# A change to a kernel

A Trainium2 kernel in raw Bass. Each change is traced through the code before it is run; then its result is given, and at the end why.

## The inputs

From the reference program:

~~~python
D_MODEL = 1024
BATCH = 1
SEQ = 512
DEPTH = 1
MLA_HEADS = 8
MLA_NOPE = 64
MLA_ROPE = 32
MLA_V = 64
MLA_Q_LORA = 512
MLA_KV_LORA = 256
DIL_HEADS = 8
DIL_HEAD_DIM = 64
DIL_PATTERNS = ((128, 1), (512, 4), (2048, 16))
DIL_WIDTH = DIL_HEADS * DIL_HEAD_DIM
MIX_WIDTH = MLA_HEADS * MLA_V + DIL_WIDTH
IN_COLS = MLA_Q_LORA + MLA_KV_LORA + MLA_ROPE + 3 * DIL_WIDTH
SPLITS = (MLA_Q_LORA,
          MLA_Q_LORA + MLA_KV_LORA,
          MLA_Q_LORA + MLA_KV_LORA + MLA_ROPE,
          MLA_Q_LORA + MLA_KV_LORA + MLA_ROPE + DIL_WIDTH,
          MLA_Q_LORA + MLA_KV_LORA + MLA_ROPE + 2 * DIL_WIDTH)
D_FF = 2816
CONV_WIDTH = 3
ROPE_THETA = 10000.0
EPS = 1e-6
Q_BLOCK = 128
NEG_INF = -1e30
N_META = 16
SSM_WIDTH = 1024
SSM_GROUP = 16
SSM_GROUPS = SSM_WIDTH // SSM_GROUP
SSM_STATE = 64
DT_MIN = 1e-3
DT_MAX = 1e-1
HGRN_WIDTH = 1024
HGRN_HEAD_DIM = 128
HGRN_HEADS = HGRN_WIDTH // HGRN_HEAD_DIM
HGRN_CHUNK = 16
_drawn_inputs = setup_inputs
def setup_inputs(seed=0):
    out = dict(first_inputs(seed))
    for name, value in second_inputs(seed + 1).items():
        if name != "x":
            out[name + "_2"] = value
    return out
def setup_inputs(seed=0):
    import zlib
    import numpy as np
    out = dict(_drawn_inputs(seed))
    spreads = {}
    factors = {'g_mix_norm': 8.0,
     'g_q_lat': 8.0,
     'g_kv_lat': 8.0,
     'g_mla_q_nope': 8.0,
     'g_mla_q_pe': 8.0,
     'g_mla_k_nope': 8.0,
     'g_mla_k_pe': 8.0,
     'g_dil_q': 8.0,
     'g_dil_k': 8.0,
     'g_ffn_norm': 2.914,
     'b_conv': 7.138,
     'mix_norm_g_2': 3.794,
     'ssm_lambda_re_2': 64.0,
     'ssm_lambda_im_2': 26.2,
     'ssm_log_dt_2': 27.784,
     'ssm_b_re_2': 36.216,
     'ssm_b_im_2': 36.768,
     'ssm_c_re_2': 37.024,
     'ssm_c_im_2': 36.824,
     'hgrn_norm_g_2': 26.353,
     'ffn_norm_g_2': 12.32,
     'conv_b_2': 25.539,
     'final_norm_g_2': 8.117}
    for name, (base, spread) in spreads.items():
        noise = np.random.default_rng([zlib.crc32(name.encode()), seed]).standard_normal(out[name].shape)
        drawn = base * np.exp(spread * noise) if base else spread * noise
        out[name] = __import__('jax').numpy.asarray(drawn.astype(out[name].dtype))
    for name, factor in factors.items():
        out[name] = (out[name] * factor).astype(out[name].dtype)
    return out
~~~

## The kernel

This version passes the check below. Parts that the changes do not touch are left out, as marked.

~~~python
from contextlib import ExitStack
import numpy as np
import concourse.bass as bass
from concourse import mybir
ALU = mybir.AluOpType
ACT = mybir.ActivationFunctionType
F32 = mybir.dt.float32
F32R = mybir.dt.float32r
I32 = mybir.dt.int32
P = 128
D = 1024
KD = D // P
META = 16
SEQ = 512
T1, T2 = SEQ, META + SEQ
HT2 = T2 // 2
QB = SEQ // P
# ... lines 18 to 28 left out
HD = 64
RD = 32
# ... lines 31 to 35 left out
UNIT = 1024
NST, NHL = 2, 4
# ... lines 38 to 55 left out
def host_constants():
    p = np.arange(P)
    ident = np.eye(P)
    ones = np.ones((P, P))
# ... lines 60 to 129 left out
        self.w_load = []
        for n, (kind, i, d) in enumerate(self.loads):
# ... lines 132 to 170 left out
def emit(nc, A, out):
    plan = make_plan()
    plan.close()
    ctx = ExitStack()
    with ctx:
        def sem(name):
            return ctx.enter_context(nc.semaphore(name))
        base = -(-nc.sbuf_base // 64) * 64
        end = nc.sbuf_usable_end
        def at(name, shape, off, dt=F32):
            n = 4 * int(np.prod(shape[1:]))
            assert base + off + n <= end, (name, base + off + n - end)
            return nc.alloc_sbuf_tensor_at(name, shape, dt, offset=base + off)
# ... lines 184 to 186 left out
        mod = at("mod", [P, 48], o + 2048)
        gsc = at("gsc", [P, 4, 8], o + 2240)
        csil = at("csil", [P, 8], o + 2368)
        small = at("small", [P, 64], o + 2400)
        o += 3072
        stage = [at(f"stage{i}", [P, UNIT], o + 4096 * i) for i in range(NST)]
        o += 4096 * NST
        whi = [at(f"whi{i}", [P, UNIT], o + 4096 * i, F32R) for i in range(NHL)]
        o += 4096 * NHL
        wlo = [at(f"wlo{i}", [P, UNIT], o + 4096 * i, F32R) for i in range(NHL)]
        o += 4096 * NHL
        xT = at("xT", [P, KD, T2], o)
        o += 4 * KD * T2
        NZU = 3
        ZUO = o
        zu = at("zu", [P, NZU, T2], o)
        o += 4 * NZU * T2
# ... lines 204 to 207 left out
        rs = at("rs", [P, T2], o)
        o += 4 * T2
        ZREG = o
        zhi = at("zhi", [P, KD, T2], o, F32R)
        zlo = at("zlo", [P, KD, T2], o + 4 * KD * T2, F32R)
        mhi = at("mhi", [P, KD, T1], ZREG, F32R)
        mlo = at("mlo", [P, KD, T1], ZREG + 16384, F32R)
        o += 8 * KD * T2
        FREE = o
# ... lines 217 to 223 stand in the diff
        prow = at("prow", [P, NBLK, P], ZREG)
# ... lines 225 to 231 stand in the diff
        pb = at("pb", [P, 4, 2, T1], LAT)
        PT = at("PT", [P, 2, 2, T1], LAT + 16384)
        TAB = LAT + 24576
        tab = at("tab", [P, 4, T1], TAB)
        acol = [at(f"acol{i}", [P, 2, 256], TAB + 8192 + 2048 * i) for i in range(2)]
# ... lines 237 to 242 stand in the diff
        wide_ring = ring[1] + [at(f"ring1{2 + i}", [P, D], TAB + 4096 * i) for i in range(2)]
        ghi = [at(f"ghi{i}", [P, 8, T2], FREE + 16896 * i, F32R) for i in range(2)]
        glo = [at(f"glo{i}", [P, 8, T2], FREE + 33792 + 16896 * i, F32R) for i in range(2)]
        ub = at("ub", [P, 2, 2 + T2], FREE + 67584)
        cv = at("cv", [P, 2, 2, T2], FREE + 67584 + 4256)
        R8 = 4 * KD * T2
        row = 4 * T2
        U5 = at("U5", [P, SG, NC5], FREE)
        Y5 = at("Y5", [P, SG, NC5], FREE)
        S5 = at("S5", [P, PAIRS, 2, NC5 + 1], FREE + R8)
        MC = FREE + R8 + 4 * PAIRS * 2 * (NC5 + 1)
        uD = [at(f"uD{i}", [P, LC, NC5], MC + row * i) for i in range(4)]
        WC = [at(f"WC{i}", [P, BP, 2, (LC + 1) * SH], MC + 4608 * i) for i in range(2)]
        TT = [at("TT0", [P, 2 * BP, P], MC + 9216), at("TT1", [P, 2 * BP, P], SQO)]
        tw = at("tw", [P, BP, (LC + 1) * SH], MC + 13312)
        MD = FREE + 50688
# ... lines 259 to 314 left out
        ps = ctx.enter_context(nc.psum_tensor("ps", [P, 8, 512], F32))
        def const(name, rows=P, n=P):
            return cst[0:rows, CONST[name]:CONST[name] + n]
        def col(name, k=0, rows=slice(0, P)):
            return par[rows, ROW[name] + k:ROW[name] + k + 1]
# ... lines 320 to 336 left out
        act_setup, dve_setup = sem("act_setup"), sem("dve_setup")
        ring_in = [sem(f"ring_in{i}") for i in range(RING)]
        landed = [sem(f"landed{i}") for i in range(NST)]
        hi_done, split_done = sem("hi_done"), sem("split_done")
# ... lines 341 to 347 stand in the diff
        a_link, v_link, p_link = sem("a_link"), sem("v_link"), sem("p_link")
        tab_ready, tab_done = sem("tab_ready"), sem("tab_done")
        gsq_done, gstat_mm, grs_done = sem("gsq_done"), sem("gstat_mm"), sem("grs_done")
        grot_mm, gcos_done, gsin_done, ghead_done = (sem("grot_mm"), sem("gcos_done"),
# ... lines 352 to 393 left out
        class Chain:
            def __init__(self, eng, sm):
                self.eng, self.sm, self.n, self.add = eng, sm, 0, None
            def __call__(self, ins):
                ins.then_inc(self.sm, 1)
# ... lines 399 to 451 left out
        def square(n, i):
            if n == 3:
                return sq3[:, i, :]
            T = T1 if n == 6 else T2
# ... lines 456 to 458 left out
        GROUPS = [
# ... lines 460 to 463 left out
            dict(tiles=[8, 9, 10, 11], gain=["gqn"] * 4, ones="b64", w=64, rot=False),
        ]
        RAW = {}
        for name, n, t0, g, i0 in (("ql", 4, 14, -2, 0), ("kvl", 2, 12, -1, 0), ("dq", 4, 0, 0, 0), ("dk", 4, 4, 1, 0),
                                   ("qp", 2, 16, 2, 0), ("kpe", 1, 18, 2, 2), ("kn", 4, 12, 3, 0), ("qn01", 2, 8, 4, 0),
                                   ("qn23", 2, 10, 4, 2)):
            for j in range(n):
                RAW[plan.job0[name] + j] = (t0 + j, g, i0 + j)
# ... lines 472 to 474 left out
        J, U = plan.job0, plan.unit0
        SCAN_STEPS = NC5 - 2
        TS2 = [0, P, 2 * P, 3 * P, T2 - P]
        STEPS = [(kind, hp, i) for kind in ("dil", "mla") for hp in range(HEADS // 2) for i in range(QB)]
        NS = len(STEPS)
        def ring_slot(a):
            g = a // KD
# ... lines 482 to 487 stand in the diff
            c = base + 2 * (t % 4) + r
            return small[:, c:c + 1]
        FFNS = [dict(T=T1, up="w_up", down="w_down", cw="cw", cb="cb", key="b1", g2=40),
# ... lines 491 to 537 left out
        def stage_free(eng, n, i=None, step=4):
            if n < NST:
                return
            eng.wait_ge(split_done, plus(plan.loads[n - NST][1] + 1, i, step))
        def load_unit(eng, n, views):
            stage_free(eng, n)
            for part, src in views:
                eng.dma_start(part(stage[n % NST]), src).then_inc(landed[n % NST], 16)
# ... lines 546 to 552 left out
        def stream_rest(eng, n0, count, view):
# ... lines 554 to 556 left out
            with eng.Fori(0, count // 4 - 1) as i:
                for j in range(4):
                    n = n0 + j
                    eng.wait_ge(split_done, i * 4 + (plan.loads[n + 4 - NST][1] + 1))
                    src = view(i, j + 4)
                    k, c = src.shape[1], src.shape[2]
                    eng.dma_start(stage[n % NST][:, 0:k * c].rearrange("p (k c) -> p k c", k=k), src)\
                       .then_inc(landed[n % NST], 16)
        def ffn_loads(eng, f):
            up, down = kpn(A[f["up"]][0]), kpn(A[f["down"]][0])
            for kind, c, n in FFN_ORDER:
                n0 = plan.w_load[U[f["key"] + kind + str(c)]]
                if f["g2"] is None and (kind, c) == ("down", 2):
                    eng.wait_ge(marks, plan.full[J[f["key"] + "up2"] + 11])
# ... lines 571 to 581 left out
        def _(sp):
            sp.dma_start(cst[:, 0:3 * P], A["consts"][:, 0:3 * P]).then_inc(s_cst, 16)
            for t in range(QB):
                sp.dma_start(xrow[:, t, :], A["x"][0, t * P:(t + 1) * P, :]).then_inc(s_xin, 16)
# ... lines 586 to 687 left out
            sp.wait_ge(s_out, 16 * QB)
        @block.scalar
        def _(act):
            link = Chain(act, a_link)
            def split_hi(u, i=None, step=4):
                slot, value = plan.landed[plan.w_load[u]]
                act.wait_ge(landed[slot], plus(value, i, 16 * step // NST))
                if u >= NHL:
                    act.wait_ge(marks, plus(plan.free[u - NHL], i, step))
                act.activation(whi[u % NHL][:], stage[slot][:], ACT.Copy).then_inc(hi_done, 1)
            def square_tile(n, j):
# ... lines 699 to 701 left out
                T = T1 if n in (3, 6) else T2
                act.activation(square(n, 1 + j % 2 if j else 0), tok(xT, j, T), ACT.Square).then_inc(sq_done, 1)
# ... lines 704 to 715 left out
            def exp_half(n, h):
                c = half(n, h)
                act.wait_ge(rln_done, 2 * (n - 3) + h + 1)
                act.activation(rs[:, c], rs[:, c], ACT.Exp, scale=-0.5).then_inc(rs_done, 1)
            def z_half(n, h, k):
                s, u = NORMS[n], nbase[n] + KD * h + k
                act.wait_ge(zu_done, u + 1)
                act.activation(s["hi"](k)[:, half(n, h)], z_slot(n, u), ACT.Identity,
                               bias=s["shift"](k) if s["shift"] else 0.0).then_inc(zhi_done, 1)
            def norm(n):
# ... lines 726 to 731 left out
                for k in range(KD):
# ... lines 733 to 735 left out
                    elif k == 5:
# ... lines 737 to 739 left out
            act.dma_start(crows[:, :], A["c"][0].rearrange("(k p) -> k p", p=P)).then_inc(s_c, 16)
            for name, src, k in PARAMS:
                flat = A[src].rearrange("a b c -> (a b c)" if len(A[src].shape) == 3 else
                                        "a b -> (a b)" if len(A[src].shape) == 2 else "a -> a")
                v, r0, done = flat.rearrange("(r c) -> r c", c=P), ROW[name], 0
                while done < k:
                    b, p0 = divmod(r0 + done, P)
# ... lines 747 to 762 stand in the diff
                for u in plan.ahead(J[name] + j):
                    split_hi(u)
            def z_high(n, k):
                s, b = NORMS[n], nbase[n]
                act.wait_ge(zu_done, b + k + 1)
                act.activation(s["hi"](k), zu[:, (b + k) % NZU, 0:s["T"]], ACT.Identity,
                               bias=s["shift"](k) if s["shift"] else 0.0).then_inc(zhi_done, 1)
# ... lines 770 to 783 stand in the diff
            split_hi(3)
            z_first(2)
            z_first(3)
            def raw(name, j, split=True):
# ... lines 788 to 791 left out
                act.wait_ge(marks, plan.full[job])
# ... lines 793 to 795 left out
                if i == 0:
                    if g in (0, 1):
                        act.wait_ge(stat_mm, sbase[g + 2])
                    elif g >= 2:
                        act.wait_ge(ghead_done, g - 1)
                act.activation(sqg[g % 2][:, i, :], src, ACT.Square).then_inc(sq_done if g < 0 else gsq_done, 1)
                if g < 0:
                    act.activation(HT[:, t, :], src, ACT.Copy).then_inc(emptied[job % 2], 1)
                else:
                    gain = GROUPS[g]["gain"][i]
                    act.activation(HT[:, t, :], src, ACT.Identity, scale=col(gain), bias=0.0).then_inc(emptied[job % 2], 1)
            def lat_scale(n):
                s = NORMS[n]
                act.wait_ge(stat_mm, sbase[n + 1])
                act.wait_ge(zu_done, nbase[n])
                link(act.activation(rs[:, 0:T1], ps[:, 3 + n, :], ACT.Ln, scale=1.0 / (s["K"] * P), bias=small[:, 0:1]))
                act.activation(rs[:, 0:T1], rs[:, 0:T1], ACT.Exp, scale=-0.5).then_inc(rs_done, 1)
# ... lines 813 to 818 left out
            def group_exp(g):
                n = len(GROUPS[g]["tiles"])
                act.wait_ge(gln_done, g + 1)
                act.activation(sqg[g % 2][:, 0:n, :], sqg[g % 2][:, 0:n, :], ACT.Exp, scale=-0.5).then_inc(grs_done, 1)
# ... lines 823 to 862 left out
            def value_out(name, j, V):
# ... lines 864 to 866 left out
                act.wait_ge(marks, plan.full[n])
                act.activation(V[:, j, :], acc(n, T1), ACT.Copy).then_inc(emptied[n % 2], 1)
# ... lines 869 to 881 left out
            for t in range(NS + 5):
# ... lines 883 to 886 left out
                if 3 <= t < NS + 3:
# ... lines 888 to 892 left out
                    act.activation(PT[:, q % 2, 0, 0:w], ps[:, 4, 0:w], ACT.Copy).then_inc(at_pt[0], 1)
                if t < NS:
                    exps(t, 1)
                if t >= 7 and t % QB == 3:
                    m = (t - 7) // QB
                    act.wait_ge(at_o, QB * m + QB)
                    act.activation(mhi[:, (m + 4) % 8, :], ps[:, 6 + m % 2, :], ACT.Copy).then_inc(mixhi, 1)
# ... lines 900 to 936 left out
            def up_job(f, c, job0, pair0, i, j):
                T, job = f["T"], job0 + j
                act.wait_ge(marks, plus(plan.full[job], i, 4))
# ... lines 940 to 944 left out
                act.activation(wide(ub[:, j % 2, 2:2 + T], T), acc(job, T), ACT.Copy).then_inc(emptied[job % 2], 1)
                if j % 2:
# ... lines 947 to 950 left out
                    if c == 2:
                        act.wait_ge(marks, plan.full[J[f["key"] + "down0"] + 7])
                    elif f["key"] != "b1":
                        act.wait_ge(marks, plan.full[J["b1down2"] + 7])
                    act.activation(ghi[c % 2][:, bass.ds(i * 2 + q, 1), 0:T].rearrange("p a t -> p (a t)"),
                                   cv[:, q, 1, 0:T], ACT.Copy).then_inc(ghi_done, 1)
            def ssm_step():
                act.wait_ge(s5_vec, 1)
                act.activation(v5[:, 2, :], v5[:, 2, :], ACT.Exp).then_inc(s5_exp, 1)
# ... lines 960 to 974 left out
            def u_job(j):
# ... lines 976 to 979 left out
                for b in range(2):
                    ins = act.activation(uD[j % 4][:, :, b * NC5 // 2:(b + 1) * NC5 // 2],
# ... lines 982 to 993 left out
            def value_job(c, j):
                n = J["i%d" % c] + j
                act.wait_ge(marks, plan.full[n])
                act.activation(Vt[:, j, c * 256:(c + 1) * 256], ps[:, 2 * (n % 2), 0:256], ACT.Copy)\
                   .then_inc(emptied[n % 2], 1)
            def k_evac(b):
# ... lines 1000 to 1002 left out
                act.activation(K16[b % 2][:, :, :].rearrange("p (q r) k -> p r q k", r=2),
                               ps[0:SH, 6:8, :].rearrange("p r (q k) -> p r q k", k=P), ACT.Copy).then_inc(k_out, 1)
# ... lines 1005 to 1027 left out
            for b in range(NB5):
                act.wait_ge(y_mm, b + 1)
                act.activation(Y5[:, 8 * b:8 * b + 8, :].rearrange("p (q r) c -> p r q c", r=2),
                               ps[:, 4:6, 0:4 * NC5].rearrange("p r (q c) -> p r q c", c=NC5), ACT.Copy).then_inc(y_done, 1)
# ... lines 1032 to 1035 left out
            def gate_log(h):
                act.wait_ge(hgate_in[h // 2], 16)
                act.activation(LF[:, h, :], KH[:, h, :], ACT.Ln, scale=gsc[:, 3, h:h + 1],
                               bias=gsc[:, 2, h:h + 1]).then_inc(lf_done, 1)
            def gate_exps(h):
# ... lines 1041 to 1043 left out
                act.activation(ex[h % 2][:, :], LF[:, h, :], ACT.Exp).then_inc(ep_done, 1)
                act.wait_ge(ep_done, h + 1)
                act.activation(LF[:, h, :], LF[:, h, :], ACT.Exp, scale=-1.0).then_inc(em_done, 1)
# ... lines 1047 to 1063 left out
            def heads_out(h):
                act.wait_ge(o_mm, h + 1)
                act.activation(QH[:, h, 0:256], ps[:, 4, 0:256], ACT.Copy)
                act.activation(QH[:, h, 256:T2], ps[:, 5, 0:272], ACT.Copy).then_inc(o_done, 1)
# ... lines 1068 to 1070 left out
            for h in range(HEADS):
# ... lines 1072 to 1074 left out
                act.activation(ko[:, :, :].rearrange("p b d -> p (b d)"), ps[:, 6, :], ACT.Copy).then_inc(ko_done, 1)
# ... lines 1076 to 1082 left out
            act.wait_ge(marks, plan.full[J["gb"] + 7])
            act.wait_ge(gelu_done, KD)
            for k in range(KD):
                act.activation(zhi[:, k, :], y5[:, k, :], ACT.Copy).then_inc(yhi_done, 1)
# ... lines 1087 to 1089 left out
            def ya_high(j):
                act.wait_ge(ya_done, j + 1)
                act.activation(yahi[:, j, :], y5[:, j, :], ACT.Copy).then_inc(yahi_done, 1)
            act.wait_ge(o_mm, HEADS)
            for j in range(8):
                ahead("glu", j)
                if j % 2:
                    for h in (j - 1, j):
                        act.wait_ge(ostat_mm, h + 1)
                        act.activation(wide(KH[:, h, :], T2), ps[:, 4 + 2 * (h % 2):6 + 2 * (h % 2), 0:HT2], ACT.Ln,
                                       scale=1.0 / P, bias=small[:, 0:1]).then_inc(oln_done, 1)
                n = J["glu"] + j
                act.wait_ge(marks, plan.full[n])
# ... lines 1103 to 1109 left out
            for j in range(8):
                ahead("sp", j)
                if j == 0:
                    for h in range(HEADS):
                        act.activation(KH[:, h, :], KH[:, h, :], ACT.Exp, scale=-0.5).then_inc(ors_done, 1)
                if 2 <= j < 6:
                    for h in (2 * j - 4, 2 * j - 3):
                        act.wait_ge(og_done, h + 1)
                        act.activation(ybhi[:, h, :], QH[:, h, :], ACT.Copy).then_inc(ybhi_done, 1)
            act.wait_ge(marks, plan.full[J["glu"] + 7])
            for j in range(8):
                ahead("hp", j)
                if j:
                    act.wait_ge(mrg_done, j)
                    act.activation(zhi[:, j - 1, :], mrg[:, j - 1, :], ACT.Copy).then_inc(mrghi_done, 1)
            act.wait_ge(mrg_done, KD)
            act.activation(zhi[:, 7, :], mrg[:, 7, :], ACT.Copy).then_inc(mrghi_done, 1)
# ... lines 1127 to 1135 left out
            for h in range(2):
# ... lines 1137 to 1139 left out
                act.activation(r, r, ACT.Exp, scale=-0.5).then_inc(rs_done, 1)
                if h == 0:
                    square_last(6, 1)
                act.wait_ge(rs_done, RS0[6] + h + 1)
# ... lines 1144 to 1147 left out
        def _(pe):
            def job(n, u, lhs_rhs, T, last_i=None, i=None):
                pass
            def products(n, T, ks, w, x_hi, x_lo, fresh=None):
                last = None
                for b, t0, t1 in halves(T):
                    out = ps[:, 2 * (n % 2) + b, 0:t1 - t0]
                    for k in range(ks):
                        if fresh and b == 0:
                            pe.wait_ge(fresh[0], fresh[1] + k + 1)
                        for a, x in ((whi, x_hi), (whi, x_lo), (wlo, x_hi)):
                            last = pe.matmul(out, w(a, k), x(k, t0, t1), start=(k == 0 and a is whi and x is x_hi),
                                             stop=(k == ks - 1 and a is wlo))
                return last
            def gemm(name, j, x_hi, x_lo, T, ks=KD, i=None, fresh=None):
                n, u = J[name] + j, U[name] + j
                pe.wait_ge(split_done, plus(u + 1, i, 4))
# ... lines 1165 to 1167 left out
                    wait_emptied(pe, n, i)
                products(n, T, ks, lambda a, k: a[u % NHL][:, k * P:(k + 1) * P], x_hi, x_lo, fresh)\
                    .then_inc(marks, 1)
            def zx(part):
# ... lines 1172 to 1178 stand in the diff
                    pe.wait_ge(xt_done, k - 1)
# ... lines 1180 to 1200 stand in the diff
                wait_emptied(pe, job)
                off = META if n == 6 else 0
                for h in range(2):
                    c = job_half(n, h)
                    o = ps[:, 2 * (job % 2) + h, 0:c.stop - c.start]
                    for k in range(ks):
                        if (h, k) == (1, ks // 2):
                            half_stats(n, 0)
                        for a, x in ((whi, x_hi), (whi, x_lo), (wlo, x_hi)):
                            mm = pe.matmul(o, a[u % NHL][:, k * P:(k + 1) * P], x(k, off + c.start, off + c.stop),
                                           start=(k == 0 and a is whi and x is x_hi), stop=(k == ks - 1 and a is wlo))
# ... lines 1212 to 1237 left out
            def first_pair(n, name):
                s = NORMS[n]
                job, u = J[name], U[name]
                for j in range(2):
                    pe.wait_ge(split_done, u + j + 1)
                    wait_emptied(pe, job + j)
                for h in range(2):
                    c = half(n, h)
                    for k in range(KD):
                        pe.wait_ge(zlo_done, nbase[n] + KD * h + k + 1)
                        for j in range(2):
                            q = 2 * ((job + j) % 2)
                            o = ps[:, q, c] if n == 3 else ps[:, q + h, 0:c.stop - c.start]
                            for a, x in ((whi, zhi), (whi, zlo), (wlo, zhi)):
                                mm = pe.matmul(o, a[(u + j) % NHL][:, k * P:(k + 1) * P], x[:, k, c],
                                               start=(k == 0 and a is whi and x is zhi), stop=(k == KD - 1 and a is wlo))
# ... lines 1254 to 1267 stand in the diff
                pe.wait_ge(zlo_done, k + 1)
# ... lines 1269 to 1276 stand in the diff
                    if k == KD - 1:
                        mm.then_inc(marks, 1)
# ... lines 1279 to 1295 stand in the diff
                pe.wait_ge(ada_done, KD * (g - 1))
                if g > 2:
                    pe.wait_ge(mod_read, g - 2)
                else:
                    pe.wait_ge(gsin_done, len(ROTS))
                for k in range(KD):
                    mm = pe.matmul(ps[:, 3 if g < 4 else 7, k:k + 1], asum[g][:, k * P:(k + 1) * P], const("ones", n=1), start=True, stop=True)
                mm.then_inc(mod_mm, 1)
            def lat_stats(n):
                for k in range(NORMS[n]["K"]):
                    pe.wait_ge(sq_done, sbase[n] + k + 1)
                    pe.matmul(ps[:, 3 + n, :], const("ones"), sqg[n - 1][:, k, :], start=k == 0,
                              stop=k == NORMS[n]["K"] - 1).then_inc(stat_mm, 1)
            def tokens_out(name, units, jobs, xh, xl, ks, kw, starts=TS2, at={}):
                for j in range(jobs):
# ... lines 1311 to 1313 left out
                    for k in range(ks):
                        uu, o = (U[name] + k // kw) % NHL, (k % kw) * 512
                        if j == 0 and k % kw == 0:
                            pe.wait_ge(split_done, U[name] + k // kw + 1)
# ... lines 1318 to 1323 left out
            def group_stats(g):
                s = GROUPS[g]
                pe.wait_ge(gsq_done, TILES[g + 1])
                if g == 0:
                    pe.wait_ge(s_cst2, 16)
                    pe.wait_ge(rs_done, 3)
# ... lines 1330 to 1348 left out
            def several(name, j, ks, x):
                n, u = J[name] + j, U[name]
                pe.wait_ge(split_done, u + 1)
# ... lines 1352 to 1452 left out
            def ffn(b):
                f = FFNS[b]
                T = f["T"]
# ... lines 1456 to 1726 left out
        def _(dve):
            link = Chain(dve, v_link)
            def split_lo(u, i=None, step=4):
                dve.wait_ge(hi_done, plus(u + 1, i, step))
                dve.tensor_tensor(wlo[u % NHL][:], stage[plan.w_load[u] % NST][:], whi[u % NHL][:].bitcast(F32),
                                  ALU.subtract).then_inc(split_done, 1)
            def residual_last(n, gate):
                job = J[RES[n]] + 7
                for h in range(2):
                    if h == 0:
                        dve.wait_ge(half_mm, n - 2)
                    else:
                        dve.wait_ge(marks, plan.full[job])
# ... lines 1740 to 1742 left out
                    if gate is not None:
                        ins = dve.scalar_tensor_tensor(out=x, in0=o, scalar=mod[:, gate + 7:gate + 8], in1=x,
                                                       op0=ALU.mult, op1=ALU.add)
                    else:
                        ins = dve.tensor_tensor(x, o, x, ALU.add)
                    ins.then_inc(emptied[job % 2] if h else res_half, 1)
            def norm(n):
# ... lines 1750 to 1752 left out
                def low(h, k):
                    u, c = nbase[n] + KD * h + k, half(n, h)
                    dve.wait_ge(zhi_done, u + 1)
# ... lines 1756 to 1759 left out
                for h in range(2):
                    dve.wait_ge(rs_done, RS0[n] + h + 1)
                    for k in range(KD):
                        u, c = nbase[n] + KD * h + k, half(n, h)
                        dve.wait_ge(zlo_done, max(u - 5, nbase[n]))
                        dve.scalar_tensor_tensor(out=z_slot(n, u), in0=x_half(n, k, h), scalar=s["gain"](k),
                                                 in1=rs[:, c], op0=ALU.mult, op1=ALU.mult).then_inc(zu_done, 1)
# ... lines 1767 to 1784 left out
            def column(r, k):
                u = 4 * r + 2 * (k // 4)
                o, w, c = acol[r % 2][:, :, :], adab[:, u:u + 2, k % 4, :], csil[:, k:k + 1]
                if k % 4 == 0:
                    for v in (u, u + 1):
                        dve.wait_ge(bulk_in[v % 8], 16 * (v // 8 + 1))
                if k == 0:
                    if r >= 2:
                        dve.wait_ge(mod_mm, r - 1)
                    link(dve.tensor_scalar(o, w, c, None, ALU.mult))
                elif k < KD - 1:
                    link(dve.scalar_tensor_tensor(out=o, in0=w, scalar=c, in1=o, op0=ALU.mult, op1=ALU.add))
                else:
                    dve.scalar_tensor_tensor(out=o, in0=w, scalar=c, in1=o, op0=ALU.mult, op1=ALU.add).then_inc(acol_done, 1)
            def columns(r, k0, k1):
                for k in range(k0, k1):
                    column(r, k)
            def modulation(r):
# ... lines 1803 to 1832 stand in the diff
                s, b = NORMS[n], nbase[n]
                if b + k >= NZU:
                    dve.wait_ge(zlo_done, b + k - NZU + 1)
                dve.scalar_tensor_tensor(out=zu[:, (b + k) % NZU, 0:s["T"]], in0=s["src"](k), scalar=s["gain"](k),
                                         in1=rs[:, 0:s["T"]], op0=ALU.mult, op1=ALU.mult).then_inc(zu_done, 1)
            def z_low(n, k):
                s, b = NORMS[n], nbase[n]
                dve.wait_ge(zhi_done, b + k + 1)
                dve.scalar_tensor_tensor(out=s["lo"](k), in0=zu[:, (b + k) % NZU, 0:s["T"]],
                                         scalar=s["shift"](k) if s["shift"] else 0.0, in1=s["hi"](k).bitcast(F32),
                                         op0=ALU.add, op1=ALU.subtract).then_inc(zlo_done, 1)
            def z_low_first(k):
                dve.wait_ge(zhi_done, k + 1)
                dve.tensor_tensor(zlo[:, k, 0:T1], zu[:, k % NZU, 0:T1], zhi[:, k, 0:T1].bitcast(F32), ALU.subtract)\
                   .then_inc(zlo_done, 1)
            modulation(0)
            split_lo(0)
            split_lo(1)
            z_low_first(0)
            z_low_first(1)
            columns(1, 0, KD)
            for r in (1, 2):
                columns(r + 1, 0, 2)
                modulation(r)
# ... lines 1857 to 1871 stand in the diff
                dve.wait_ge(ring_in[a % RING], 16 * ((a - 16) // RING + 1))
                if k == 0:
                    dve.wait_ge(mod_mm, 4 if g < 4 else 5)
                    dve.tensor_scalar(asum[g][:, :], w[:, :], csil[:, k:k + 1], None, ALU.mult).then_inc(ada_done, 1)
# ... lines 1876 to 1879 left out
            def read_mod(g):
                dve.wait_ge(mod_mm, g + 3)
                dve.tensor_tensor(mod[:, KD * g:KD * g + KD], ps[:, 3 if g < 4 else 7, 0:KD],
                                  par[:, ROW["b_ada"] + KD * g:ROW["b_ada"] + KD * g + KD], ALU.add).then_inc(mod_read, 1)
            def ahead(name, j):
                for u in plan.ahead(J[name] + j):
                    split_lo(u)
            def rotated(g, p):
# ... lines 1888 to 1891 left out
                for m in range(n):
                    ins = dve.tensor_tensor(rtp[:, m, :], ps[:, 1 + 2 * m, :], tab[:, w + 1, :], ALU.mult)
                ins.then_inc(gsin_done, 1)
# ... lines 1895 to 1913 left out
            dve.wait_ge(rs_done, 2)
# ... lines 1915 to 1923 left out
            dve.wait_ge(rs_done, 3)
# ... lines 1925 to 1971 left out
            def masked(q, r):
                kind, hp, i = STEPS[q]
                w = (i + 1) * P
                scale = (HD + RD if kind == "mla" else HD) ** -0.5
# ... lines 1976 to 2008 left out
            def residual(job, T, gate, m, i, base):
                dve.wait_ge(marks, plus(plan.full[job], i, 4))
                x = xT[:, bass.ds(plus(m, i, 4), 1), META if T == T1 else 0:T2]
                x = wide(x.rearrange("p a t -> p (a t)"), T)
                if gate is not None:
                    ins = dve.scalar_tensor_tensor(out=x, in0=acc(job, T), scalar=mod[:, bass.ds(plus(gate + m, i, 4), 1)],
                                                   in1=x, op0=ALU.mult, op1=ALU.add)
                else:
                    ins = dve.tensor_tensor(x, acc(job, T), x, ALU.add)
                ins.then_inc(emptied[job % 2], 1)
# ... lines 2019 to 2239 left out
                link(dve.tensor_tensor(dtmp[:, :, :], const("ident", SH, SH).unsqueeze(1).to_broadcast(shape),
                                       Dg[:, 8 * b:8 * b + 8].unsqueeze(2).to_broadcast(shape), ALU.mult))
# ... lines 2242 to 2340 left out
            for h in range(HEADS):
# ... lines 2342 to 2359 left out
                for k in range(2):
                    ins = dve.copy_predicated(
# ... lines 2362 to 2364 left out
                ins.then_inc(sT_done, 1)
# ... lines 2366 to 2368 left out
            for k in range(KD):
                dve.wait_ge(yhi_done, k + 1)
                dve.tensor_tensor(zlo[:, k, :], y5[:, k, :], zhi[:, k, :].bitcast(F32), ALU.subtract).then_inc(ylo_done, 1)
            dve.wait_ge(ylo_done, KD)
            def ya_low(j):
                dve.wait_ge(yahi_done, j + 1)
                dve.tensor_tensor(yalo[:, j, :], y5[:, j, :], yahi[:, j, :].bitcast(F32), ALU.subtract).then_inc(yalo_done, 1)
# ... lines 2376 to 2384 left out
            for j in range(8):
# ... lines 2386 to 2401 left out
                dve.wait_ge(marks, plan.full[n])
# ... lines 2403 to 2405 left out
            def merged_low(j):
                dve.wait_ge(mrghi_done, j + 1)
                dve.tensor_tensor(zlo[:, j, :], mrg[:, j, :], zhi[:, j, :].bitcast(F32), ALU.subtract).then_inc(mrglo_done, 1)
            for j in range(8):
                ahead("hp", j)
                n, m = J["hp"] + j, KD + j
                dve.wait_ge(marks, plan.full[n])
# ... lines 2413 to 2427 left out
            for h in range(2):
# ... lines 2429 to 2433 left out
                dve.wait_ge(rs_done, RS0[6] + h + 1)
# ... lines 2435 to 2437 left out
        def _(pool):
            pool.dma_start(posi[:, :], A["positions"][0:1, :].to_broadcast([P, SEQ])).then_inc(s_pos, 16)
            pool.memset(small[:, 0:8], EPS).then_inc(pads, 1)
# ... lines 2441 to 2446 left out
            def ada_load(a):
                if a in (16, 17):
                    pool.wait_ge(mod_mm, 4)
                elif a in (24, 25):
# ... lines 2451 to 2453 left out
                elif 36 <= a < 42:
                    pool.wait_ge(ada_done, a - 19)
                    pool.wait_ge(ring_in[a % RING], 16 * ((a - 16) // RING))
                elif a >= 16 + RING:
                    pool.wait_ge(ada_done, a - 15 - RING)
# ... lines 2459 to 2473 stand in the diff
                pool.wait_ge(tab_done, 1)
                pool.tensor_tensor(HT[:, t0:t0 + n, :], HT[:, t0:t0 + n, :],
                                   tab[:, w:w + 1, :].to_broadcast([P, n, T1]), ALU.mult).then_inc(gcos_done, 1)
# ... lines 2477 to 2541 left out
            for k in range(2):
                ins = pool.memset(TT[k][:, :, :], 0.0)
            ins.then_inc(tt_zero, 1)
            for b in range(NB5):
# ... lines 2546 to 2555 left out
                pool.tensor_tensor(o, o, t, ALU.subtract).then_inc(wc_done, 1)
# ... lines 2557 to 2594 left out
            def value_rows(h, b):
# ... lines 2596 to 2598 left out
                else:
                    pool.wait_ge(dec_done, HEADS)
                    pool.wait_ge(marks, plan.full[J["i3"] + TB2 - 1])
# ... lines 2602 to 2657 left out
~~~

## The check

Each version is built for the chip and then run in the instruction-level simulator with its race detector on. The run must end, and the outputs must be finite and agree with the reference within bounds. A version can fail by a data race, a semaphore race, a deadlock, NaN or inf, wrong values, a read of memory that it has not written, or a refusal by the build. The simulator fills memory that was never written with NaN and refuses most reads of bytes that still belong to an earlier tile. The race detector takes semaphore waits and drains, with what follows from them, as order. Queue order serves between TensorE's matmuls and transposes, except in the row-tile case below; on another engine it does not order a compute instruction's write after an earlier compute instruction's read, whatever the distance. It also counts as data races, when nothing orders them, two engines on one PSUM bank and 32-partition quadrant, reads included; two matmuls from different row tiles of one tiling mode into one bank and quadrant; and two Pool instructions in which different Q7 cores both read or both write the same 16 partitions, the cores being counted from each operand's start partition. A wait on an engine's compute instruction covers its earlier compute instructions. Most reads of SBUF or PSUM bytes last written under another tensor's name are refused, padding included.

## Change 1, to the kernel above

~~~diff
--- before.py
+++ after.py
@@ -217,7 +217,6 @@
         HT = at("HT", [P, 19, T1], FREE)
         xrow = at("xrow", [P, QB, D], FREE)
         adab = at("adab", [P, NADA, 4, 256], FREE + 16384)
-        xn = at("xn", [P, KD, T1], FREE)
         Vm = at("Vm", [P, QB, 512], FREE + 38912)
         Vd = at("Vd", [P, QB, 512], FREE + 38912 + 8192)
         sqg = [at("sqg0", [P, NLN, T1], FREE + 38912 + 8192), at("sqg1", [P, NLN, T1], FREE + 38912)]
@@ -225,7 +224,6 @@
         metar = at("metar", [META, D], ZREG + 8192)
         crows = at("crows", [KD, P], ZREG + 6144)
         xsq = at("xsq", [P, D], ZREG + 16384)
-        diag = at("diag", [P, QB, P], ZREG + 20480)
         LAT = FREE + 38912 + 16384
         lhi = at("lhi", [P, 6, T1], LAT, F32R)
         llo = at("llo", [P, 6, T1], LAT + 12288, F32R)
@@ -237,6 +235,7 @@
         posi = at("posi", [P, T1], TAB + 12288, I32)
         posf = at("posf", [P, T1], TAB + 14336)
         angt = at("angt", [P, 2, T1], TAB + 8192)
+        diag = at("diag", [P, QB, P], TAB + 14336)
         asum = {g: at(f"asum{g}", [P, D], b) for g, b in ((2, TAB + 8192), (3, ZUO + 8192), (4, TAB + 8192), (5, TAB + 12288))}
         rtp = at("rtp", [P, 2, T1], TAB + 8192 + 4096)
         ring = [[at(f"ring{n}{i}", [P, D], b + 4096 * i) for i in range(RING)] for n, b in enumerate((FREE + 16384, ZUO))]
@@ -341,7 +340,7 @@
         marks = sem("marks")
         emptied = [sem(f"emptied{i}") for i in range(2)]
         ada_done, mod_mm, conv_mid = sem("ada_done"), sem("mod_mm"), sem("conv_mid")
-        prow_t = sem("prow_t")
+        start_mm = sem("start_mm")
         xt_mm, xt_done = sem("xt_mm"), sem("xt_done")
         sq_done, stat_mm, rs_done = sem("sq_done"), sem("stat_mm"), sem("rs_done")
         zu_done, zhi_done, zlo_done = sem("zu_done"), sem("zhi_done"), sem("zlo_done")
@@ -482,6 +481,9 @@
             return ring[0][a % RING] if g == 2 else wide_ring[a % 4] if g == 4 else ring[1][a % RING]
         SUM_STEPS = [t for t in range(HEADS // 2 * QB, NS) if t % QB >= 2]
         FIRST_BANK = (0, 2, 1, 3)
+        XN_AT = (2, 3, 6, 7, 8, 9, 10, 11)
+        def xn(k):
+            return ps[:, 5 + k % 3, :]
         def least(t, r):
             return small[:, 8 + 2 * (t % 4) + r:9 + 2 * (t % 4) + r]
         def total(t, r, base=16):
@@ -747,16 +749,18 @@
                     m = min(k - done, P - p0)
                     act.dma_start(prow[p0:p0 + m, b, :], v[done:done + m, :]).then_inc(s_par, 16)
                     done += m
-            act.wait_ge(prow_t, 1)
+            act.wait_ge(start_mm, 1)
             act.activation(csil[:, :], ps[:, 2, 0:KD], ACT.Silu).then_inc(act_setup, 1)
             act.wait_ge(pads, 1)
             act.wait_ge(s_xin, 16 * QB)
             for t in range(QB):
                 link(act.activation(xsq[:, :], xrow[:, t, :], ACT.Square, accum_out=small[:, 48 + t:49 + t]))
             link(act.activation(small[:, 52:56], small[:, 48:52], ACT.Ln, scale=1.0 / D, bias=small[:, 0:1]))
-            act.activation(small[:, 56:60], small[:, 52:56], ACT.Exp, scale=-0.5).then_inc(act_setup, 1)
-            act.wait_ge(prow_t, 2)
-            act.activation(rs[:, 0:T1], ps[:, 3, :], ACT.Copy).then_inc(rs_done, 1)
+            act.activation(small[:, 56:60], small[:, 52:56], ACT.Exp, scale=-0.5).then_inc(rs_done, 1)
+            for k in range(4, KD):
+                act.wait_ge(xt_done, 4)
+                act.wait_ge(xt_mm, k + 1)
+                act.activation(xT[:, k, META:T2], ps[:, 5 + k % 2, :], ACT.Copy).then_inc(xt_done, 1)
             split_hi(0)
             split_hi(1)
             def ahead(name, j):
@@ -770,14 +774,17 @@
             def z_first(r):
                 act.wait_ge(dve_setup, 4 + r)
                 for k in (2 * r, 2 * r + 1):
-                    act.wait_ge(zu_done, k + 1)
                     if k < 6:
+                        act.wait_ge(start_mm, XN_AT[k])
                         if k >= NZU:
                             act.wait_ge(zlo_done, k - NZU + 1)
-                        act.activation(zu[:, k % NZU, 0:T1], xn[:, k, :], ACT.Identity, scale=gsc[:, 0, k:k + 1],
+                        act.activation(zu[:, k % NZU, 0:T1], xn(k), ACT.Identity, scale=gsc[:, 0, k:k + 1],
                                        bias=mod[:, k:k + 1])
-                    act.activation(zhi[:, k, 0:T1], xn[:, k, :], ACT.Identity, scale=gsc[:, 0, k:k + 1],
-                                   bias=mod[:, k:k + 1]).then_inc(zhi_done, 1)
+                        act.activation(zhi[:, k, 0:T1], xn(k), ACT.Identity, scale=gsc[:, 0, k:k + 1],
+                                       bias=mod[:, k:k + 1]).then_inc(zhi_done, 1)
+                    else:
+                        act.wait_ge(zu_done, 4 * (k - 5))
+                        act.activation(zhi[:, k, 0:T1], zu[:, k % NZU, 0:T1], ACT.Copy).then_inc(zhi_done, 1)
             z_first(0)
             split_hi(2)
             z_first(1)
@@ -1172,7 +1179,7 @@
                 return lambda k, a, b: part[:, k, a:b]
             pe.wait_ge(s_cst, 16)
             pe.wait_ge(s_c, 16)
-            pe.transpose(ps[:, 2, 0:KD], crows[:, :], const("ident", KD, KD)).then_inc(prow_t, 1)
+            pe.transpose(ps[:, 2, 0:KD], crows[:, :], const("ident", KD, KD)).then_inc(start_mm, 1)
             pe.wait_ge(s_xin, 16 * QB)
             for k in range(KD):
                 if k >= 2:
@@ -1180,21 +1187,30 @@
                 for t in range(QB):
                     mm = pe.transpose(ps[:, 5 + k % 2, t * P:(t + 1) * P], xrow[:, t, k * P:(k + 1) * P], const("ident"))
                 mm.then_inc(xt_mm, 1)
+            def scaled_turn(k):
+                if k == 2:
+                    pe.wait_ge(dve_setup, 3)
+                elif k > 2:
+                    pe.wait_ge(zhi_done, k - 2)
+                for t in range(QB):
+                    mm = pe.matmul(ps[:, 5 + k % 3, t * P:(t + 1) * P], xrow[:, t, k * P:(k + 1) * P], diag[:, t, :],
+                                   start=True, stop=True)
+                mm.then_inc(start_mm, 1)
             pe.wait_ge(dve_setup, 1)
-            for t in range(QB):
-                mm = pe.matmul(ps[:, 3, t * P:(t + 1) * P], const("ones"), diag[:, t, :], start=True, stop=True)
-            mm.then_inc(prow_t, 1)
+            pe.wait_ge(xt_done, KD)
+            scaled_turn(0)
+            scaled_turn(1)
             pe.wait_ge(s_par, 16 * n_par)
             pe.wait_ge(s_par2, 16 * n_par2)
             for b in range(NBLK):
                 r = min(P, NROWS - b * P)
                 mm = pe.transpose(ps[:, 1, b * P:b * P + r], prow[0:r, b, :], const("ident", r, r))
-            mm.then_inc(prow_t, 1)
+            mm.then_inc(start_mm, 1)
             pe.wait_ge(s_meta, 16)
             for k in range(KD):
                 mm = pe.transpose(ps[:, 7, k * META:(k + 1) * META], metar[:, k * P:(k + 1) * P],
                                   const("ident", META, META))
-            mm.then_inc(prow_t, 1)
+            mm.then_inc(start_mm, 1)
             def last_job(n, x_hi, x_lo, ks, between=None, behind=None):
                 job, u = J[RES[n]] + 7, U[RES[n]] + 7
                 pe.wait_ge(split_done, u + 1)
@@ -1254,14 +1270,13 @@
                             if (h, k) == (1, KD - 1):
                                 mm.then_inc(marks, 1)
             def block_sums(r):
-                if r in (1, 2):
-                    pe.wait_ge(xt_done, KD)
-                if r == 3:
-                    pe.wait_ge(dve_setup, 3)
+                if r:
+                    pe.wait_ge(dve_setup, 3 + r)
                 pe.wait_ge(acol_done, r + 1)
                 for i in range(2):
                     for kind in range(2):
-                        mm = pe.matmul(ps[:, 4 + r, 2 * i + kind:2 * i + kind + 1], acol[r % 2][:, kind, i * P:(i + 1) * P],
+                        c = 4 * r + 2 * i + kind
+                        mm = pe.matmul(ps[:, 4, c:c + 1], acol[r % 2][:, kind, i * P:(i + 1) * P],
                                        const("ones", n=1), start=True, stop=True)
                 mm.then_inc(mod_mm, 1)
             def first_products(k, jobs):
@@ -1269,8 +1284,6 @@
                 for j in jobs:
                     if k == 0:
                         pe.wait_ge(split_done, j + 1)
-                        if j == 3:
-                            pe.wait_ge(rs_done, 1)
                     for a, x in ((whi, zhi), (whi, zlo), (wlo, zhi)):
                         mm = pe.matmul(ps[:, FIRST_BANK[j], :], a[j][:, k * P:(k + 1) * P], x[:, k, 0:T1],
                                        start=(k == 0 and a is whi and x is zhi), stop=(k == KD - 1 and a is wlo))
@@ -1279,17 +1292,25 @@
             block_sums(0)
             first_products(0, (0, 1))
             first_products(1, (0, 1))
+            scaled_turn(2)
+            scaled_turn(3)
             block_sums(1)
             first_products(0, (2,))
             first_products(1, (2,))
+            scaled_turn(4)
+            scaled_turn(5)
             block_sums(2)
             first_products(2, (0, 1, 2))
             first_products(3, (0, 1, 2))
+            scaled_turn(6)
+            scaled_turn(7)
+            block_sums(3)
+            first_products(4, (0, 1, 2))
+            first_products(5, (0, 1, 2))
             for k in range(4):
                 first_products(k, (3,))
-            block_sums(3)
-            for k in range(4, KD):
-                first_products(k, (0, 1, 2))
+            first_products(6, (0, 1, 2))
+            first_products(7, (0, 1, 2))
             for k in range(4, KD):
                 first_products(k, (3,))
             def ada_sums(g):
@@ -1803,30 +1824,29 @@
                 dve.wait_ge(mod_mm, r + 1)
                 for i in range(2):
                     k = 2 * r + i
-                    link(dve.scalar_tensor_tensor(out=gsc[:, 0, k:k + 1], in0=ps[:, 4 + r, 2 * i:2 * i + 1],
+                    link(dve.scalar_tensor_tensor(out=gsc[:, 0, k:k + 1], in0=ps[:, 4, 4 * r + 2 * i:4 * r + 2 * i + 1],
                                                   scalar=mod[:, 8 + k:9 + k], in1=col("g_mix", k), op0=ALU.add, op1=ALU.mult))
-                    ins = dve.tensor_tensor(mod[:, k:k + 1], ps[:, 4 + r, 2 * i + 1:2 * i + 2], col("b_ada", k), ALU.add)
+                    ins = dve.tensor_tensor(mod[:, k:k + 1], ps[:, 4, 4 * r + 2 * i + 1:4 * r + 2 * i + 2], col("b_ada", k), ALU.add)
                     if i == 0:
                         link(ins)
                     else:
                         ins.then_inc(dve_setup, 1)
             dve.wait_ge(act_setup, 1)
-            for k in range(KD):
+            for k in range(4):
                 dve.wait_ge(xt_mm, k + 1)
                 dve.tensor_copy(xT[:, k, META:T2], ps[:, 5 + k % 2, :]).then_inc(xt_done, 1)
-                if k in (2, 4, 6):
-                    column(0, k // 2 - 1)
+            columns(0, 0, 3)
             dve.wait_ge(s_cst, 16)
-            dve.wait_ge(act_setup, 2)
+            dve.wait_ge(rs_done, 1)
             for t in range(QB):
                 ins = dve.tensor_scalar(diag[:, t, :], const("ident"), small[:, 56 + t:57 + t], None, ALU.mult)
             ins.then_inc(dve_setup, 1)
             columns(0, 3, KD)
-            dve.wait_ge(prow_t, 3)
+            dve.wait_ge(start_mm, 4)
             dve.tensor_copy(par[:, 0:NROWS], ps[:, 1, 0:NROWS]).then_inc(dve_setup, 1)
             dve.wait_ge(dve_setup, 2)
             link(dve.tensor_scalar(mod[:, 8:16], par[:, ROW["b_ada"] + 8:ROW["b_ada"] + 16], 1.0, None, ALU.add))
-            dve.wait_ge(prow_t, 4)
+            dve.wait_ge(start_mm, 5)
             dve.tensor_copy(xT[:, :, 0:META], ps[:, 7, 0:KD * META].rearrange("p (k t) -> p k t", k=KD))\
                .then_inc(dve_setup, 1)
             def z_unit(n, k):
@@ -1857,15 +1877,16 @@
                 columns(r + 1, 2, KD)
                 z_low_first(2 * r)
                 z_low_first(2 * r + 1)
+                split_lo(r + 1)
             modulation(3)
             dve.wait_ge(dve_setup, 7)
             for k in (6, 7):
-                dve.wait_ge(zu_done, k + 1)
+                dve.wait_ge(start_mm, XN_AT[k])
                 dve.wait_ge(zlo_done, k - NZU + 1)
-                link(dve.tensor_scalar(zu[:, k % NZU, 0:T1], xn[:, k, :], gsc[:, 0, k:k + 1], mod[:, k:k + 1], ALU.mult, ALU.add))
+                dve.tensor_scalar(zu[:, k % NZU, 0:T1], xn(k), gsc[:, 0, k:k + 1], mod[:, k:k + 1], ALU.mult, ALU.add)\
+                   .then_inc(zu_done, 4)
             z_low_first(6)
             z_low_first(7)
-            dve.wait_ge(split_done, 4)
             def ada(a):
                 g, k = divmod(a, KD)
                 w = ring_slot(a)
@@ -2459,15 +2480,6 @@
                 g, k = divmod(a, KD)
                 pool.dma_start(ring_slot(a)[:, :], w_ada[:, k, g * D:(g + 1) * D])\
                     .then_inc(ring_in[a % RING], 16)
-            pool.wait_ge(xt_done, KD)
-            pool.wait_ge(rs_done, 1)
-            for k in range(KD):
-                pool.tensor_tensor(xn[:, k, :], xT[:, k, META:T2], rs[:, 0:T1], ALU.mult).then_inc(zu_done, 1)
-            for u in (2, 3):
-                pool.wait_ge(hi_done, u + 1)
-                pool.wait_ge(split_done, u)
-                pool.tensor_tensor(wlo[u][:], stage[plan.w_load[u] % NST][:], whi[u][:].bitcast(F32), ALU.subtract)\
-                    .then_inc(split_done, 1)
             def cosines(g, p):
                 t0, n, w = piece(g, p)
                 pool.wait_ge(grot_mm, ROTS.index((g, p)) + 1)
~~~

### Trace

1. Hunks in order.
 - Buffers: `xn` in SBUF goes. `diag` (4·128·4 = 2048 bytes) moves from ZREG+20480 to TAB+14336, the range of `posf`.
 - Names: `prow_t` becomes `start_mm`. `XN_AT` is added, and `xn(k)` is PSUM bank 5+k%3.
 - ACT start: the rstd Exp now increments `rs_done`. ACT copies xT tiles 4..7.
 - `z_first`: k<6 reads PSUM, and k=6,7 copies `zu`.
 - PE: `scaled_turn(k)` replaces the ones×diag matmul. Block sums all go to bank 4, columns 4r..4r+3. The first products are reordered.
 - DVE: copies xT 0..3, then columns 0..2. It takes `split_lo(2)` and `split_lo(3)`, and for k=6,7 increments `zu_done` by 4.
 - Pool: the xn products and the splits of units 2,3 go.

2. Values of `start_mm`. PE increments it in order: crows 1, turn 0 is 2, turn 1 is 3, par 4, meta 5, turns 2..7 are 6..11. `XN_AT = (2, 3, 6, 7, 8, 9, 10, 11)` matches each k. DVE waits for 4 before reading par and for 5 before reading meta, and ACT waits for 1 before Silu. All agree.

3. Arithmetic of `scaled_turn`. A matmul gives lhsT.T @ rhs, so out[d, tok] = sum over p of xrow[p,t,d]·diag[p,t,tok], which is x[tok,d]·r[tok]. That is the old `xT * rs`. Each of the four t pieces fills its own 128 columns with `start=True`. Clearing the bank's written bits harms nothing, since no piece is accumulated later (the Trainium skill's PSUM page: bits are cleared, not data).

4. The xT evacuation. PE transpose k waits `xt_done` k-1. DVE supplies 1..4. ACT waits `xt_done` 4 before its first increment, so the two engines' increments are ordered, and it then gives 5..8. Transpose 6 waits 5 (ACT's k=4, same bank 5), and transpose 7 waits 6. Could ACT be stuck before that? It needs `start_mm` 1, pads and s_xin, none of which hangs on later PE work. Banks: DVE's last read, k=3 in bank 6, is covered before transpose 5 by the wait for 4.

5. Reuse of banks 5..7 by turns.
 - Turns 0,1 (banks 5,6) follow `pe.wait_ge(xt_done, KD)`.
 - Turn 2 takes bank 7, where meta stood. `pe.wait_ge(dve_setup, 3)` is the meta copy: diag 1, par 2, meta 3.
 - Turn 3 takes bank 5 after zhi_done 1, turn 5 bank 7 after 3, turn 7 bank 6 after 5. Each is k-2, the count at which tile k-3 was read by both ACT instructions, the later one incrementing.
 - `xn(6)` and `xn(7)` are read by DVE only, after `start_mm` 10 and 11.

6. Bank 4. Could block_sums(r) write while DVE reads sums r-1? `pe.wait_ge(dve_setup, 3 + r)` gives 4,5,6, the last increments of modulation 0,1,2. modulation(3) reads bank 4 last. `lat_stats(1)` writes bank 4 later: PE's first_products(7) waits zlo_done 8, and DVE issues z_low_first(7) only after `dve.wait_ge(dve_setup, 7)`. The same chain covers bank 5 for lat_stats(2), because zhi(6) waits zu_done 4, set by DVE's read of xn(6).

7. Banks 1, 2, 3. Job 2 takes bank 1 after block_sums(1), which waited dve_setup 4, past the par read. Job 1 takes bank 2 after acol_done 1, past act_setup 1 and Silu. Bank 3 has no early user now, so dropping `pe.wait_ge(rs_done, 1)` exposes nothing.

8. `zu_done`. Pool used to give 8; now DVE gives 4 and 8. ACT waits `4 * (k - 5)`: 4 for k=6, 8 for k=7. The base 8 for norm 1 stands. Is an increment of 4 legal on a compute instruction? The Trainium skill's overview says "compute semaphores by 1" under constraints. The printed code shows no other compute increment above 1. Nothing printed shows a builder check, so this stays a residual risk.

9. Slots of `zu`. k=6 uses slot 0. DVE waits zlo_done 4, so z_low_first(3) has read it, and that op had waited zhi_done 4, covering ACT's write. k=7 uses slot 1 after zlo_done 5. z_low_first(6) waits zhi_done 7, which ACT gives after zu_done 4, so the same-engine read after write on DVE goes through semaphores and the dropped `link` is covered.

10. Deadlock walk.
 - PE: block_sums(0), then products 0,1 for jobs 0,1 (zlo 1,2; splits 1,2). DVE delivers these after modulation(0), with ACT z_first(0) at dve_setup 4.
 - Turns 2,3 need zhi 1. block_sums(1) needs acol_done 2, from `columns(1, 0, KD)`.
 - DVE r=1: modulation(1) takes mod_mm 2. zhi 3,4 come from z_first(1) with start_mm 6,7. split_lo(2) needs hi_done 3, from ACT before z_first(1).
 - PE job 2 takes split_done 3, then turns 4,5 (zhi 2,3), then block_sums(2) with acol_done 3.
 - DVE r=2: column(3,0) takes mod_mm 2, modulation(2) takes 3, and z_first(2) takes start_mm 8,9, given before block_sums(2). split_lo(3) takes hi_done 4.
 - PE turn 7 takes zhi 5, and block_sums(3) takes acol_done 4, neither behind modulation(3). DVE then gets mod_mm 4, followed by start_mm 10,11. Job 3 waits split_done 4, given before modulation(3). No cycle.

11. Splits. Load 2 needs split_done 1 and load 3 needs 2, as before. All four increments are DVE's in order, so the removed `dve.wait_ge(split_done, 4)` had only guarded Pool's increments.

12. `diag` placement. acol ends at TAB+12288, posi covers 12288..14336, and diag 14336..16384. Its old place fell in zlo (ZREG+16896 onward), which is written while turns still run; the move avoids that. Who writes `posf`? Those lines are left out. If DVE writes it after the first norm, DVE has waited `start_mm` 11, past every diag read. An early writer would clash, but none is printed. `asum5` and `rtp` share the range and come later, with `asum5` written after mod_mm 5.

13. `xrow` at FREE must now live to turn 7. HT writes need marks, which come at k=7 products after turn 7. adab and ring[0] start at FREE+16384, exactly past xrow's 16384 bytes.

14. Removed Pool waits: xt_done, rs_done 1, hi_done, split_done. The printed ada_load for a=16,17 has its own `mod_mm` 4, past all adab reads. The condition for a=24,25, over the zu range, is left out. The last xT writes by ACT reach DVE through PE's xt_done 8 and start_mm. `rs_done` keeps count 1, `rs` has no printed early reader left, and act_setup tops at 1 with printed waiters asking 1.

15. Weighing. No certain fault appears. The riskiest new access is PE overwriting banks 5..7 under ACT's reads, closed by `pe.wait_ge(zhi_done, k - 2)`. Residual risks are the unseen `posf` writer and the increment of 4. The forecast is a pass.

Verdict before the run: it passes the check (chance of passing: 77 in 100).

### Result

The version passed the check. It also gave the right result on a Trainium2 chip.

## Why change 1 passed

A near version failed with a data race:

~~~text
PsumBankConflict: PSUM bank conflict (core 0): DVE READ(ps) and the earlier Activation READ(ps) both use PSUM bank 5, partitions 0-31, and nothing orders them: the earlier instruction is Activation instruction #46 and engine DVE is only synchronized with Activation instructions through #45.
Prior Instruction I-1301 : ACT Activation wait:S[start_mm]>=10 out=[dt.float32r@zhi_69_set+3168:[[4224, 128], [1, 512]]] in=[dt.float32@ps_set+2560:[[4096, 128], [1, 512]], dt.float32@mod_51_set+6:[[48, 128], [1, 1]], dt.float32@gsc_52_set+6:[[32, 128], [1, 1]], 0] func=ActivationFunctionType.Identity  update:S[zhi_done]++1
[cut]
~~~

From that version to this one:

~~~diff
--- before.py
+++ after.py
@@ -775,12 +775,15 @@
                 act.wait_ge(dve_setup, 4 + r)
                 for k in (2 * r, 2 * r + 1):
-                    act.wait_ge(start_mm, XN_AT[k])
                     if k < 6:
+                        act.wait_ge(start_mm, XN_AT[k])
                         if k >= NZU:
                             act.wait_ge(zlo_done, k - NZU + 1)
                         act.activation(zu[:, k % NZU, 0:T1], xn(k), ACT.Identity, scale=gsc[:, 0, k:k + 1],
                                        bias=mod[:, k:k + 1])
-                    act.activation(zhi[:, k, 0:T1], xn(k), ACT.Identity, scale=gsc[:, 0, k:k + 1],
-                                   bias=mod[:, k:k + 1]).then_inc(zhi_done, 1)
+                        act.activation(zhi[:, k, 0:T1], xn(k), ACT.Identity, scale=gsc[:, 0, k:k + 1],
+                                       bias=mod[:, k:k + 1]).then_inc(zhi_done, 1)
+                    else:
+                        act.wait_ge(zu_done, 4 * (k - 5))
+                        act.activation(zhi[:, k, 0:T1], zu[:, k % NZU, 0:T1], ACT.Copy).then_inc(zhi_done, 1)
             z_first(0)
             split_hi(2)
@@ -1881,5 +1884,6 @@
                 dve.wait_ge(start_mm, XN_AT[k])
                 dve.wait_ge(zlo_done, k - NZU + 1)
-                link(dve.tensor_scalar(zu[:, k % NZU, 0:T1], xn(k), gsc[:, 0, k:k + 1], mod[:, k:k + 1], ALU.mult, ALU.add))
+                dve.tensor_scalar(zu[:, k % NZU, 0:T1], xn(k), gsc[:, 0, k:k + 1], mod[:, k:k + 1], ALU.mult, ALU.add)\
+                   .then_inc(zu_done, 4)
             z_low_first(6)
             z_low_first(7)
~~~

The place most easily broken is the last pair of tiles, where ACT and DVE share the work on `xn(k)`. ACT computes `zhi` and DVE computes `zu` for k=6 and 7. In the near version both are released by the same `start_mm` value.

In the near version ACT read `xn(k)` for these tiles too. The blamed ACT instruction waits `S[start_mm]>=10`, reads `ps_set+2560` (2560/512 = bank 5) and uses `mod_51_set+6`, so it is the `zhi` read of `xn(6)`. The DVE side is not named in full; likely it is the `tensor_scalar` on `xn(6)`, released by the same `XN_AT[6]` = 10. DVE was synchronized only through Activation #45, which fits `z_low_first(5)` having waited `zhi_done` 6.

This version keeps PSUM to DVE there: `act.wait_ge(zu_done, 4 * (k - 5))` precedes a copy from `zu`, and DVE gives `.then_inc(zu_done, 4)`.

The deciding rule is that two engines may not be on one PSUM bank and quadrant unordered, reads included. The message and the check state it. The Trainium skill's PSUM page agrees, having measured `PSUM_COLLISION` for ScalarE-read with VectorE-read. No chip run of the near version is shown.

The trace in hindsight. The forecast was right. Step 5 decided it with "read by DVE only, after `start_mm` 10 and 11", backed by step 9 on `zu` slots 0 and 1. It did not spell out the read-against-read hazard, and step 15 ranked PE's overwrite of banks 5..7 as riskiest instead; that overwrite is indeed closed by `zhi_done` k-2.

Step 12 rested on the left-out writer of `posf`, and step 14 left the a=24,25 condition unseen. The pass shows no race reported from either. Step 8's doubt, an increment of 4 on a DVE instruction, is settled for this kernel: the build and simulator took it and the chip run gave the right result.

To carry over. When a shared operand moves from SBUF into PSUM, list every engine that reads each bank and check that any two of them, two readers included, are ordered by a semaphore on the same bank and quadrant.
